# A change to a kernel

A Trainium2 kernel in Tile. Each change is traced through the code before it is run; then its result is given, and at the end why.

## The inputs

From the reference program:

~~~python
D_MODEL = 1024
BATCH = 1
SEQ = 256
DEPTH = 2
D_POOL = D_MODEL // 2
POOL_WINDOWS = (2, 4, 8, 16)
N_POOL_GROUPS = len(POOL_WINDOWS)
POOL_GROUP = D_POOL // N_POOL_GROUPS
D_ATTN = D_MODEL // 2
HEAD_DIM = 64
N_HEADS = D_ATTN // HEAD_DIM
DILATED_PATTERNS = ((128, 1), (512, 4), (2048, 16))
Q_BLOCK = 128
D_IN = D_POOL + 3 * D_ATTN
D_FF = 2816
N_EXPERTS = 8
TOP_K = 2
D_FF_EXPERT = 3584
EPS = 1e-6
N_DENSE = (DEPTH + 1) // 2
N_MOE = DEPTH // 2
kernel_name = "hybrid_pool_dilated_attn_moe_block"
_drawn_inputs = setup_inputs
def setup_inputs(seed: int = 0) -> dict:
    key = jax.random.key(seed)
    ks = jax.random.split(key, 20)
    f32 = jnp.float32
    nrm = lambda k, shape, fan_in: jax.random.normal(k, shape, f32) * (fan_in ** -0.5)
    gain = lambda k, shape: 1.0 + 0.05 * jax.random.normal(k, shape, f32)
    return {
        "x": jax.random.normal(ks[0], (BATCH, SEQ, D_MODEL), f32),
        "norm_mix": gain(ks[1], (DEPTH, D_MODEL)),
        "w_in": nrm(ks[2], (DEPTH, D_MODEL, D_IN), D_MODEL),
        "w_pool": nrm(ks[3], (DEPTH, N_POOL_GROUPS, POOL_GROUP, POOL_GROUP), POOL_GROUP),
        "pool_scale": gain(ks[4], (DEPTH, D_POOL)),
        "attn_gain": gain(ks[5], (DEPTH, D_ATTN)),
        "w_out": nrm(ks[6], (DEPTH, D_MODEL, D_MODEL), D_MODEL),
        "norm_ffn": gain(ks[7], (DEPTH, D_MODEL)),
        "ffn_wg": nrm(ks[8], (N_DENSE, D_MODEL, D_FF), D_MODEL),
        "ffn_wu": nrm(ks[9], (N_DENSE, D_MODEL, D_FF), D_MODEL),
        "ffn_wd": nrm(ks[10], (N_DENSE, D_FF, D_MODEL), D_FF),
        "w_router": nrm(ks[11], (N_MOE, D_MODEL, N_EXPERTS), D_MODEL),
        "moe_wg": nrm(ks[12], (N_MOE, N_EXPERTS, D_MODEL, D_FF_EXPERT), D_MODEL),
        "moe_wu": nrm(ks[13], (N_MOE, N_EXPERTS, D_MODEL, D_FF_EXPERT), D_MODEL),
        "moe_wd": nrm(ks[14], (N_MOE, N_EXPERTS, D_FF_EXPERT, D_MODEL), D_FF_EXPERT),
        "final_norm": gain(ks[15], (D_MODEL,)),
    }
def setup_inputs(seed=0):
    import zlib
    import numpy as np
    out = dict(_drawn_inputs(seed))
    spreads = {}
    factors = {}
    for name, (base, spread) in spreads.items():
        noise = np.random.default_rng([zlib.crc32(name.encode()), seed]).standard_normal(out[name].shape)
        drawn = base * np.exp(spread * noise) if base else spread * noise
        out[name] = __import__('jax').numpy.asarray(drawn.astype(out[name].dtype))
    for name, factor in factors.items():
        out[name] = (out[name] * factor).astype(out[name].dtype)
    return out
~~~

## The kernel

This version passes the check below. Parts that the changes do not touch are left out, as marked.

~~~python
from contextlib import ExitStack
import numpy as np
import concourse.bass as bass
import concourse.tile as tile
from concourse import mybir
from concourse.bass import ds
from concourse._compat import with_exitstack
F32 = mybir.dt.float32
F32R = mybir.dt.float32r
BF16 = mybir.dt.bfloat16
I32 = mybir.dt.int32
AF = mybir.ActivationFunctionType
ALU = mybir.AluOpType
EngineType = mybir.EngineType
AX = mybir.AxisListType
P = 128
SEQ = 256
NT = 2
D = 1024
NK = 8
DEPTH = 2
NH = 8
HD = 64
NG = 4
D_FF = 2816
NFU = D_FF // 256
NE = 8
D_FFE = 3584
NC_E = D_FFE // 512
EPS = 1e-6
NEG = -1e30
PIECE = 2048
VROW = NH * 65 + 64
PAD = 16
HALF = PIECE // 2
RAW_BUFS = 9
MORE_BUFS = 3
SPLIT_BUFS = 4
LOOKAHEAD = 2
NO = NE - 1
NN = 3
HP = P // 2
WIDE_AHEAD = 3
G_MIX = 0
G_FFN = 16
G_POOL = 32
G_ATTN = 40
G_END = 48
C_ID = 0
C_GAIN = 128
C_CT = C_GAIN + G_END
C_BIAS = C_CT + 384
C_INV = C_BIAS + 384
C_TRI = C_INV + 64
C_TIE = C_TRI + 128
C_FIN = C_CT
C_IOTA = C_FIN + D
C_END = C_IOTA + 128
@with_exitstack
def hybrid_kernel(ctx: ExitStack, tc: tile.TileContext, x_d, cst_d, fin_d, router_d,
                  wpool_d, win_d, wout_d, ffn_d, moe_d, out_d):
    nc = tc.nc
    const = ctx.enter_context(tc.tile_pool(name="const", bufs=1))
    ring = ctx.enter_context(tc.tile_pool(name="ring", bufs=RAW_BUFS))
    small = ctx.enter_context(tc.tile_pool(name="small", bufs=2))
    work = ctx.enter_context(tc.tile_pool(name="work", bufs=2))
    ps = ctx.enter_context(tc.tile_pool(name="ps", bufs=2, space=bass.MemoryType.PSUM))
    xs = const.tile([P, NT, D], F32, name="xs")
    cst = const.tile([P, C_END], F32, name="cst")
    router = const.tile([P, NK, NE], F32, name="router")
    nc.scalar.dma_start(cst[:, 0:C_CT], cst_d[:, 0:C_CT])
    nc.sync.dma_start(xs[:, 0, :], x_d[0:P, :])
    gains = cst[:, C_GAIN:C_GAIN + G_END]
    ident = cst[:, C_ID:C_ID + P]
    junk = const.tile([P, 512], BF16, name="junk")
    half = const.tile([P, 1], F32, name="half")
# ... lines 77 to 80 left out
    def nm(s):
        uid[0] += 1
        return f"{s}_{uid[0]}"
    def bank(tag, bufs):
        return ps.tile([P, 512], F32, tag=tag, name=nm("ps" + tag), bufs=bufs)
    def bank_a():
        return bank("A", 4)
    def bank_s():
        return bank("S", 2)
    def bank_t():
        return bank("T", 2)
    more = []
    turn = [0]
    def raw_tile():
        i = turn[0]
        turn[0] += 1
        if more and i % (RAW_BUFS + MORE_BUFS) >= RAW_BUFS:
            return more[0].tile([P, PIECE], F32, tag="more", name=nm("raw"), bufs=MORE_BUFS)
        return ring.tile([P, PIECE], F32, tag="raw", name=nm("raw"), bufs=RAW_BUFS)
    class Split:
        def __init__(self, src, whole=True, dmas=1):
            self.raw = raw_tile()
            n = PIECE // dmas
            for i in range(dmas):
                nc.sync.dma_start(self.raw[:, i * n:(i + 1) * n], src[..., i * n:(i + 1) * n])
            self.parts = [None, None]
            if whole:
                for i in range(2):
                    self.part(i)
        def part(self, i):
            hi = ring.tile([P, HALF], F32R, tag="hi", name=nm("hi"), bufs=SPLIT_BUFS)
            lo = ring.tile([P, HALF], F32R, tag="lo", name=nm("lo"), bufs=SPLIT_BUFS)
            v = self.raw[:, i * HALF:(i + 1) * HALF]
            nc.scalar.activation(hi, v, AF.Copy)
            nc.vector.tensor_tensor(lo, v, hi.bitcast(F32), op=ALU.subtract)
            self.parts[i] = (hi, lo)
        def at(self, c0, n):
            i, c = divmod(c0, HALF)
            return tuple(v[:, c:c + n] for v in self.parts[i])
    stage = Split
    def mm3(out, x, w, first, last, x_moves=False):
        for i, (a, b) in enumerate(((x[0], w[0]), (x[1], w[0]), (x[0], w[1]))):
            lhs, rhs = (b, a) if x_moves else (a, b)
            nc.tensor.matmul(out, lhs, rhs, start=first and i == 0, stop=last and i == 2)
    def sumsq(ss, i, src, n):
        nc.scalar.activation(junk, src, AF.Square, scale=n ** -0.5, accum_out=ss[:, i:i + 1])
    def rstd_to(out, ss, parts):
        mean = small.tile([P, 1], F32, tag="mean", name=nm("mean"), bufs=4)
        if parts == 2:
            nc.vector.tensor_scalar(mean, ss[:, 0:1], ss[:, 1:2], EPS, op0=ALU.add, op1=ALU.add)
        else:
            nc.vector.tensor_scalar(mean, ss[:, 0:1], EPS, None, op0=ALU.add)
        nc.gpsimd.tensor_tensor(out, mean, half, op=ALU.pow)
    def new_ss():
        return small.tile([P, 2], F32, tag="ss", name=nm("ss"), bufs=4)
    def split_evac(*parts):
        for hi, lo, src, g in parts:
            if g is None:
                nc.scalar.activation(hi, src, AF.Copy)
            else:
                nc.scalar.activation(hi, src, AF.Copy, scale=g)
        for hi, lo, src, g in parts:
            if g is None:
                nc.vector.tensor_tensor(lo, src, hi.bitcast(F32), op=ALU.subtract)
            else:
                nc.vector.scalar_tensor_tensor(lo, src, g, hi.bitcast(F32), op0=ALU.mult, op1=ALU.subtract)
    def gain(base, k):
        return gains[:, base + k:base + k + 1]
    def turned(src, nk, hi, lo, k0, t, gbase):
        for kb in range(0, nk, 4):
            pt = bank_t()
            for k in range(4):
                nc.tensor.transpose(pt[:, k * P:(k + 1) * P], src[:, (kb + k) * P:(kb + k + 1) * P], ident)
            for k in range(4):
                split_evac((hi[:, k0 + kb + k, t * P:(t + 1) * P], lo[:, k0 + kb + k, t * P:(t + 1) * P],
                            pt[:, k * P:(k + 1) * P], gain(gbase, kb + k)))
    class Norm:
        def __init__(self):
            self.r = small.tile([P, NT], F32, tag="r", name=nm("r"), bufs=2)
        def of(self, t):
            return self.r[:, t:t + 1]
        def add(self, t, acc, prev):
            for nb in range(2):
                v = xs[:, t, nb * 512:(nb + 1) * 512]
                if prev is None:
                    nc.vector.tensor_tensor(v, v, acc[nb, t], op=ALU.add)
                else:
                    nc.vector.scalar_tensor_tensor(v, acc[nb, t], prev.of(t), v, op0=ALU.mult, op1=ALU.add)
        def stats(self, t):
            ss = new_ss()
            for nb in range(2):
                sumsq(ss, nb, xs[:, t, nb * 512:(nb + 1) * 512], D)
            rstd_to(self.of(t), ss, 2)
        def spread(self, pool):
            bank = bank_t()
            one = pool.tile([P, P], F32, tag="one", name=nm("one"), bufs=1)
            nc.gpsimd.memset(one, 1.0)
            for t in range(NT):
                diag = pool.tile([P, P], F32, tag="diag", name=nm("diag"), bufs=2)
                nc.vector.tensor_scalar(diag, ident, self.of(t), None, op0=ALU.mult)
                nc.tensor.matmul(bank[:, t * P:(t + 1) * P], one, diag, start=True, stop=True)
            bc = pool.tile([P, SEQ], F32, tag="rbc", name=nm("rbc"), bufs=1)
            nc.vector.tensor_copy(bc, bank[:, 0:SEQ])
            return bc.unsqueeze(1).to_broadcast([P, 2, SEQ])
    def tok(hi, lo, k, t):
        return hi[:, k, t * P:(t + 1) * P], lo[:, k, t * P:(t + 1) * P]
    def hpair(pool):
        return (pool.tile([P, NK, SEQ], F32R, tag="hh", name=nm("hh"), bufs=2),
                pool.tile([P, NK, SEQ], F32R, tag="hl", name=nm("hl"), bufs=2))
    def mixer(l, pool, norm, hh, hl, early=None):
        wpool = pool.tile([P, NG, P], F32, tag="wpool", name=nm("wpool"), bufs=1)
        va = pool.tile([P, NT, VROW], F32, tag="va", name=nm("va"), bufs=1)
        nc.gpsimd.memset(va, 1.0)
        up = pool.tile([P, NG, PAD + SEQ], F32, tag="up", name=nm("up"), bufs=1)
        nc.gpsimd.memset(up[:, :, 0:PAD], 0.0)
        qT = pool.tile([P, 4, SEQ], F32, tag="qT", name=nm("qT"), bufs=1)
        kT = pool.tile([P, 4, SEQ], F32, tag="kT", name=nm("kT"), bufs=1)
        def proj_t(piece, evac):
            w = stage(win_d[l, piece])
            pb = bank_a()
            for cb in range(2):
                for k in range(NK):
                    mm3(pb[:, cb * 256:(cb + 1) * 256], (hh[:, k, :], hl[:, k, :]), w.at(k * 256 + cb * P, P),
                        k == 0, k == NK - 1, x_moves=True)
            evac(pb.rearrange("p (c t) -> p c t", c=2))
        def scores(h):
# ... lines 207 to 213 left out
            m = small.tile([P, 2], F32, tag="m", name=nm("m"), bufs=4)
            nc.vector.tensor_reduce(m[:, 0:1], sb[:, 0:128], axis=AX.X, op=ALU.max)
            nc.vector.tensor_reduce(m[:, 1:2], sb[:, 128:384], axis=AX.X, op=ALU.max)
            nm_ = small.tile([P, 2], F32, tag="nm", name=nm("nm"), bufs=4)
            nc.vector.tensor_tensor(nm_, m, negr, op=ALU.mult)
            p = pool.tile([P, 512], F32, tag="p", name=nm("p"), bufs=4)
# ... lines 220 to 235 left out
        identb = pool.tile([P, P], BF16, tag="identb", name=nm("identb"), bufs=1)
        nc.vector.tensor_copy(identb, ident)
        biasb = pool.tile([P, 384], BF16, tag="biasb", name=nm("biasb"), bufs=1)
        nc.vector.tensor_copy(biasb, cst[:, C_BIAS:C_BIAS + 384])
        negr = small.tile([P, NT], F32, tag="negr", name=nm("negr"), bufs=2)
# ... lines 241 to 248 left out
        y = [pool.tile([P, D], F32, tag="xn", name=nm("y"), bufs=2) for t in range(NT)]
        for h in range(NH):
# ... lines 251 to 254 left out
            pm = pool.tile([P, 384], F32, tag="pm", name=nm("pm"), bufs=2)
# ... lines 256 to 260 left out
            rd = small.tile([P, 2], F32, tag="rd", name=nm("rd"), bufs=4)
# ... lines 262 to 268 left out
        def y_part(k0, t, src, gbase):
            part = y[t][:, k0 * P:k0 * P + 512]
            ss = new_ss()
            sumsq(ss, 0, src, 512)
            r = small.tile([P, 1], F32, tag="ry", name=nm("ry"), bufs=4)
            rstd_to(r, ss, 1)
            nc.vector.tensor_scalar(part, src, r, None, op0=ALU.mult)
            turned(part, 4, yh, yl, k0, t, gbase)
        for g2 in range(2):
# ... lines 278 to 280 left out
            for step in range(2 * g2 + 2):
# ... lines 282 to 284 left out
                nxt = pool.tile([P, 2, PAD + SEQ], F32, tag=f"win{step % 2}", name=nm("win"), bufs=1)
# ... lines 286 to 292 left out
                head = pool.tile([P, PAD], F32, tag="head", name=nm("head"), bufs=2)
# ... lines 294 to 301 left out
        def out_proj(kh, nb, t, w):
            for k in range(4):
                kk = 4 * kh + k
                mm3(acc[nb, t], tok(yh, yl, kk, t), w.at(k * 512, 512), kk == 4, kk == 3)
# ... lines 306 to 311 left out
        for nb in range(2):
# ... lines 313 to 317 left out
    def dense_ffn(l, i, pool, norm, hh, hl):
        acc = {(nb, t): bank_a() for t in range(NT) for nb in range(2)}
        def gated(a, ub):
            nc.vector.tensor_tensor(a, a, ub, op=ALU.mult)
            return a
        def a_tile(n):
            return work.tile([P, 512], F32, tag="a", name=nm("a"), bufs=2)[:, 0:n]
        def parted(a):
            ah = pool.tile([P, 512], F32R, tag="p", name=nm("ah"), bufs=4)
            al = pool.tile([P, 512], F32R, tag="p", name=nm("al"), bufs=4)
            split_evac((ah, al, a, None))
            return ah, al
# ... lines 330 to 360 left out
        def down_part(j, parts, w, t):
            for kk in range(2):
                c = kk * 256 + t * P
                for nb in range(2):
                    mm3(acc[nb, t], (parts[0][:, c:c + P], parts[1][:, c:c + P]), w.at(kk * D + nb * 512, 512),
                        j == 0 and kk == 0, j == NFU - 1 and kk == 1)
# ... lines 367 to 376 left out
        last = [(NFU - 2 + n, (prev, parts)[n], stage(ffn_d[i, NFU - 2 + n, 2])) for n in range(2)]
        return acc, lambda t: [down_part(j, p, w, t) for j, p, w in last]
    def handover(pool, gbase, acc=None, close=None, prev=None):
        norm = Norm()
        hh, hl = hpair(pool)
        for t in range(NT):
            if close is not None:
                close(t)
                norm.add(t, acc, prev)
            turned(xs[:, t, :], NK, hh, hl, 0, t, gbase)
            norm.stats(t)
        return norm, hh, hl
    def moe(l, pool, acc, close):
        hnh = pool.tile([P, NT, D], F32R, tag="hnh", name="hnh", bufs=1)
        hnl = pool.tile([P, NT, D], F32R, tag="hnl", name="hnl", bufs=1)
        logits = pool.tile([P, NT, NE], F32, tag="logits", name="logits", bufs=1)
        sel = pool.tile([P, NT, NE], BF16, tag="sel", name="sel", bufs=1)
        tie = cst[:, C_TIE:C_TIE + 64].rearrange("p (e j) -> p e j", j=NE)
        norm = Norm()
        grouter = pool.tile([P, NK, NE], F32, tag="grouter", name="grouter", bufs=1)
        nc.vector.tensor_tensor(grouter, router, gains[:, G_FFN + l * NK:G_FFN + (l + 1) * NK].unsqueeze(2)
                                .to_broadcast([P, NK, NE]), op=ALU.mult)
        trib = pool.tile([P, P], BF16, tag="trib", name="trib", bufs=1)
        nc.gpsimd.tensor_copy(trib, cst[:, C_TRI:C_TRI + P])
        oneb = pool.tile([P, P], BF16, tag="oneb", name="oneb", bufs=1)
        nc.gpsimd.memset(oneb, 1.0)
        def route(t):
            xn = xs[:, t, :]
            lb = bank_s()
            for kb in range(0, NK, 4):
                pt = bank_t()
                for k in range(4):
                    nc.tensor.transpose(pt[:, k * P:(k + 1) * P], xn[:, (kb + k) * P:(kb + k + 1) * P], ident)
                hk = work.tile([P, 512], F32, tag="a", name=nm("hk"), bufs=2)
                if kb:
                    nc.vector.tensor_copy(hk, pt)
                else:
                    nc.scalar.activation(hk, pt, AF.Copy)
                for k in range(4):
                    nc.tensor.matmul(lb[0:NE, 0:P], grouter[:, kb + k, :], hk[:, k * P:(k + 1) * P],
                                     start=kb + k == 0, stop=kb + k == NK - 1)
            norm.stats(t)
            lt = pool.tile([NE, P], F32, tag="lt", name=nm("lt"), bufs=2)
            nc.vector.tensor_copy(lt, lb[0:NE, 0:P])
            lb2 = bank_s()
            nc.tensor.transpose(lb2[:, 0:NE], lt, ident[0:NE, 0:NE])
            nc.vector.tensor_scalar(logits[:, t, :], lb2[:, 0:NE], norm.of(t), None, op0=ALU.mult)
            shape = [P, NE, NE]
            l_e = logits[:, t, :].unsqueeze(2).to_broadcast(shape)
            l_j = logits[:, t, :].unsqueeze(1).to_broadcast(shape)
            gt = pool.tile(shape, F32, tag="gt", name=nm("gt"), bufs=2)
            eq = pool.tile(shape, F32, tag="eq", name=nm("eq"), bufs=2)
            nc.vector.tensor_tensor(eq, l_j, l_e, op=ALU.is_equal)
            nc.vector.tensor_tensor(gt, l_j, l_e, op=ALU.is_gt)
            nc.vector.tensor_tensor(eq, eq, tie, op=ALU.mult)
            nc.vector.tensor_tensor(gt, gt, eq, op=ALU.add)
            rank = pool.tile([P, NE], F32, tag="rank", name=nm("rank"), bufs=2)
            nc.vector.tensor_reduce(rank, gt, axis=AX.X, op=ALU.add)
            nc.vector.tensor_scalar(sel[:, t, :], rank, 1.5, None, op0=ALU.is_lt)
            split_evac((hnh[:, t, :], hnl[:, t, :], xn, None))
        for t in range(NT):
            close(t)
            norm.add(t, acc, None)
            route(t)
        cb = bank_s()
        nc.tensor.matmul(cb[:, 0:8], trib, sel[:, 0, :], start=True, stop=True)
        nc.tensor.matmul(cb[:, 8:16], oneb, sel[:, 0, :], start=True, stop=False)
        nc.tensor.matmul(cb[:, 8:16], trib, sel[:, 1, :], start=False, stop=True)
        slot = pool.tile([P, NT, NE], F32, tag="slot", name="slot", bufs=1)
        nc.vector.tensor_tensor(slot, sel, cb[:, 0:16].rearrange("p (t e) -> p t e", e=NE), op=ALU.mult)
        class Group:
            def __init__(self, wide, narrow=None):
                self.wide, self.narrow = wide, narrow
                self.n = P if narrow is None else P + HP
                self.pm = pool.tile([P, NT, 2 * P], F32R, tag="pm", name=nm("pm"), bufs=2)
                self.rslot = pool.tile([P, 2], F32, tag="rslot", name=nm("rslot"), bufs=3)
                self.banks = {}
                wide.group, wide.col = self, 0
                wide.xg = [pool.tile([P, NK, P], F32R, tag=tag, name=nm(tag), bufs=2) for tag in ("xh", "xl")]
                if narrow is not None:
                    narrow.group, narrow.col = self, 1
                    narrow.xg = pool.tile([P, NK, HP], F32, tag="xs", name=nm("xn"), bufs=2)
            def mask(self, i):
                t, col = i % NT, i // NT
                if col == 0:
                    nc.vector.tensor_scalar(self.pm[:, t, 0:P], cst[:, C_IOTA:C_IOTA + P], self.wide.slot_col(t),
                                            None, op0=ALU.is_equal)
                elif self.narrow is not None:
                    nc.vector.tensor_scalar(self.pm[:, t, P:2 * P].rearrange("p (b s) -> p b s", b=2),
                                            cst[:, C_IOTA:C_IOTA + HP].unsqueeze(1).to_broadcast([P, 2, HP]),
                                            self.narrow.slot_col(t), None, op0=ALU.is_equal)
            def gather(self, j):
                bank = self.banks[j] = bank_t()
                for i in range(2):
                    k = 2 * j + i
                    n = 0
                    for part in (hnh, hnl):
                        for t in range(NT):
                            nc.tensor.matmul(bank[:, i * 256:i * 256 + self.n], part[:, t, k * P:(k + 1) * P],
                                             self.pm[:, t, 0:self.n], start=n == 0, stop=n == 3)
                            n += 1
            def evac(self, j):
                bank = self.banks.pop(j)
                parts = []
                for i in range(2):
                    k = 2 * j + i
                    g = gain(G_FFN + l * NK, k)
                    parts.append((self.wide.xg[0][:, k, :], self.wide.xg[1][:, k, :], bank[:, i * 256:i * 256 + P], g))
                    if self.narrow is not None:
                        nc.scalar.activation(self.narrow.xg[:, k, :], bank[:, i * 256 + P:i * 256 + P + HP], AF.Copy,
                                             scale=g)
                split_evac(*parts)
            def gather_scale(self):
                self.rb = bank_t()
                for col in range(1 if self.narrow is None else 2):
                    for t in range(NT):
                        nc.tensor.matmul(self.rb[:, col:col + 1], self.pm[:, t, col * P:(col + 1) * P].bitcast(F32),
                                         norm.of(t), start=t == 0, stop=t == NT - 1)
            def evac_scale(self):
                n = 1 if self.narrow is None else 2
                nc.vector.tensor_copy(self.rslot[:, 0:n], self.rb[:, 0:n])
        class Job:
            def __init__(self, src, slot_col, gate_col):
                self.src, self.slot_col, self.gate_col = src, slot_col, gate_col
                self.y = None
                self.banks = {}
            def scale(self):
                return self.group.rslot[:, self.col:self.col + 1]
            def turn_mask(self):
                self.tb = bank_t()
                for t in range(NT):
                    nc.tensor.transpose(self.tb[:, t * P:(t + 1) * P],
                                        self.group.pm[:, t, self.col * P:(self.col + 1) * P].bitcast(F32), ident)
            def evac_mask(self):
                self.pT = pool.tile([P, NT * P], F32R, tag=self.kind + "pT", name=nm("pT"), bufs=1)
                nc.scalar.activation(self.pT, self.tb[:, 0:NT * P], AF.Copy)
            def evac_y(self, nb):
                yh = pool.tile([P, 512], F32R, tag="ah", name=nm("yh"), bufs=2)
                yl = pool.tile([P, 512], F32R, tag="al", name=nm("yl"), bufs=2)
                split_evac((yh, yl, self.y[nb], None))
                self.yp[nb] = yh, yl
            def add(self, nb, t):
                xv = xs[:, t, nb * 512:(nb + 1) * 512]
                nc.vector.scalar_tensor_tensor(xv, self.banks.pop((nb, t)), self.gate_col(t), xv, op0=ALU.mult, op1=ALU.add)
        class Wide(Job):
            kind = "w"
            splits = True
            def start(self):
                self.y = [bank_s() for nb in range(2)]
                self.yp = {}
            def evac(self, nb):
                self.evac_y(nb)
            def scatter(self, nb, t):
                b = self.banks[nb, t] = bank_s()
                for i in range(2):
                    nc.tensor.matmul(b, self.pT[:, t * P:(t + 1) * P], self.yp[nb][i], start=i == 0, stop=i == 1)
        class Narrow(Job):
            kind = "n"
            splits = False
            def start(self):
                self.y = [bank_a()]
                self.yp = {}
            def evac(self, nb):
                if nb == 0:
                    self.evac_y(0)
            def scatter(self, nb, t):
                b = self.banks[nb, t] = bank_a()
                rows = slice(nb * HP, (nb + 1) * HP)
                for i in range(2):
                    nc.tensor.matmul(b, self.pT[rows, t * P:(t + 1) * P], self.yp[0][i][rows, :], start=i == 0, stop=i == 1)
        class Chunk:
            def __init__(self, job, c):
                self.job, self.c = job, c
                self.n = 512 if job.splits else 256
            def silu(self):
                self.a = work.tile([P, 512], F32, tag="a", name=nm("a"), bufs=2)[:, 0:self.n]
                nc.scalar.activation(self.a, self.g[:, 0:self.n], AF.Silu, scale=self.job.scale())
            def gate_up(self):
                nc.vector.tensor_tensor(self.a, self.a, self.u[:, 0:self.n], op=ALU.mult)
            def turn(self):
                self.tb = bank_t()
                for j in range(self.n // P):
                    nc.tensor.transpose(self.tb[:, j * P:(j + 1) * P], self.a[:, j * P:(j + 1) * P], ident)
            def evac(self):
                if self.job.splits:
                    self.ah = pool.tile([P, 512], F32R, tag="ah", name=nm("ah"), bufs=2)
                    self.al = pool.tile([P, 512], F32R, tag="al", name=nm("al"), bufs=2)
                    split_evac((self.ah, self.al, self.tb, None))
                else:
                    self.aT = pool.tile([P, 256], F32, tag="aT", name=nm("aT"), bufs=1)
                    nc.vector.tensor_copy(self.aT, self.tb[:, 0:256])
            def up(self, kind, h, w):
                if h == 0:
                    setattr(self, kind, bank_a())
                bank = getattr(self, kind)
                for i in range(2):
                    k = 2 * h + i
                    if self.job.splits:
                        mm3(bank, tuple(v[:, k, :] for v in self.job.xg), tuple(v[:, i * 512:(i + 1) * 512] for v in w),
                            k == 0, k == NK - 1)
                    else:
                        for half in range(2):
                            c = i * 512 + half * 256
                            nc.tensor.matmul(bank[half * HP:(half + 1) * HP, 0:256], self.job.xg[:, k, :], w[:, c:c + 256],
                                             start=k == 0, stop=k == NK - 1)
            def down(self, h, w):
# ... lines 583 to 596 left out
        def run(items, gathers):
# ... lines 598 to 606 left out
            before, after = {}, {}
            def at(s, f, *a):
                before.setdefault(s, []).append((f, a))
            def then(s, f, *a):
                after.setdefault(s, []).append((f, a))
            for n, ch in enumerate(chunks):
                b, nx, job = base[n], base[n + 1], ch.job
                final = n == len(chunks) - 1
                if ch.c == 3:
                    then(b + 1, job.turn_mask)
                    at(b + 2, job.evac_mask)
                at(b + 4, ch.silu)
                at(b + 8, ch.gate_up)
                if final:
                    then(b + 9, ch.turn)
                    at(b + 10, ch.evac)
                else:
                    then(nx + 3, ch.turn)
                    at(nx + 5, ch.evac)
                if ch.c == NC_E - 1 and not final:
                    e0 = base[n + 2]
                    for i in range(4):
                        nb, t = divmod(i, 2)
                        if t == 0:
                            at(e0 + 2 * nb, job.evac, nb)
                        then(e0 + 1 + i, job.scatter, nb, t)
                        at(e0 + 3 + i, job.add, nb, t)
                if (job, ch.c) in gathers:
                    make = gathers[job, ch.c]
                    made = []
                    for i in range(4):
                        at(b + i, lambda i=i, made=made, make=make: (made or made.append(make()), made[0].mask(i)))
                    for j in range(4):
                        then(b + 7 + j, lambda j=j, made=made: made[0].gather(j))
                        at(b + 8 + j, lambda j=j, made=made: made[0].evac(j))
                    then(b + 11, lambda made=made: made[0].gather_scale())
                    at(b + 12, lambda made=made: made[0].evac_scale())
            pieces = {}
            def fetch(s):
                kind, n, h = steps[s]
                if h % 2 == 0:
                    i = {"g": 0, "u": 2, "d": 4}[kind] + h // 2
                    pieces[s] = pieces[s + 1] = Split(chunks[n].job.src(chunks[n].c, i), whole=False)
                if chunks[n].job.splits:
                    pieces[s].part(h % 2)
            for s in range(LOOKAHEAD):
                fetch(s)
            for s in range(max(end, *before, *after) + 1):
# ... lines 655 to 658 left out
                if s < end:
                    kind, n, h = steps[s]
                    piece = pieces.pop(s)
                    if chunks[n].job.splits:
                        w = piece.parts[h % 2]
                    else:
                        w = piece.raw[:, h % 2 * HALF:(h % 2 + 1) * HALF]
                    if kind == "d":
                        chunks[n].down(h, w)
                    else:
                        chunks[n].up(kind, h, w)
                for f, a in after.get(s, ()):
                    f(*a)
            job = chunks[-1].job
            for nb in range(2):
                job.evac(nb)
            for t in range(NT):
                for nb in range(2):
                    job.scatter(nb, t)
                    job.add(nb, t)
                final_stats(t)
        first = Wide(lambda c, i: moe_d[0, c, i], lambda t: slot[:, t, 0:1], lambda t: gate[:, t, 0:1])
        g0 = Group(first)
        for i in range(NT):
            g0.mask(i)
        for j in range(NK // 2):
            g0.gather(j)
            g0.evac(j)
        g0.gather_scale()
        g0.evac_scale()
        nb_ = bank_t()
        for t in range(NT):
            nc.tensor.matmul(nb_[:, 0:NE], oneb, sel[:, t, :], start=t == 0, stop=t == NT - 1)
        counts = pool.tile([P, NE], F32, tag="counts", name="counts", bufs=1)
        nc.vector.tensor_copy(counts, nb_[:, 0:NE])
        shape7 = [P, NO, NO]
        c_e = counts[:, 1:NE].unsqueeze(2).to_broadcast(shape7)
        c_j = counts[:, 1:NE].unsqueeze(1).to_broadcast(shape7)
        less = pool.tile(shape7, F32, tag="less", name="less", bufs=1)
        same = pool.tile(shape7, F32, tag="same", name="same", bufs=1)
        nc.vector.tensor_tensor(less, c_j, c_e, op=ALU.is_lt)
        nc.vector.tensor_tensor(same, c_j, c_e, op=ALU.is_equal)
        nc.vector.tensor_tensor(same, same, tie[:, 1:NE, 1:NE], op=ALU.mult)
        nc.vector.tensor_tensor(less, less, same, op=ALU.add)
        order = pool.tile([P, NO], F32, tag="order", name="order", bufs=1)
        nc.vector.tensor_reduce(order, less, axis=AX.X, op=ALU.add)
        iota0 = pool.tile([P, NO], F32, tag="iota0", name="iota0", bufs=1)
        nc.vector.tensor_scalar(iota0, cst[:, C_IOTA:C_IOTA + NO], -1.0, None, op0=ALU.add)
        place = pool.tile(shape7, F32, tag="place", name="place", bufs=1)
        nc.vector.tensor_tensor(place, order.unsqueeze(1).to_broadcast(shape7), iota0.unsqueeze(2).to_broadcast(shape7),
                                op=ALU.is_equal)
        def placed(out, v):
            tmp = pool.tile(shape7, F32, tag="placed", name=nm("placed"), bufs=2)
            nc.vector.tensor_tensor(tmp, place, v.unsqueeze(1).to_broadcast(shape7), op=ALU.mult)
            nc.vector.tensor_reduce(out, tmp, axis=AX.X, op=ALU.add)
        which = pool.tile([P, NO], F32, tag="which", name="which", bufs=1)
        placed(which, cst[:, C_IOTA:C_IOTA + NO])
        which_i = pool.tile([P, NO], I32, tag="which_i", name="which_i", bufs=1)
        nc.vector.tensor_copy(which_i, which)
        slot_o = pool.tile([P, NT, NO], F32, tag="slot_o", name="slot_o", bufs=1)
        for t in range(NT):
            placed(slot_o[:, t, :], slot[:, t, 1:NE])
        gate = pool.tile([P, NT, NE], F32, tag="gate", name="gate", bufs=1)
        mx = pool.tile([P, NT], F32, tag="mx", name="mx", bufs=1)
        nc.vector.tensor_reduce(mx, logits, axis=AX.X, op=ALU.max)
        dif = pool.tile([P, NT, NE], F32, tag="dif", name="dif", bufs=1)
        nc.vector.tensor_tensor(dif, logits, mx.unsqueeze(2).to_broadcast([P, NT, NE]), op=ALU.subtract)
        nc.scalar.activation(dif, dif, AF.Exp)
        nc.vector.tensor_tensor(dif, dif, sel, op=ALU.mult)
        den = pool.tile([P, NT], F32, tag="den", name="den", bufs=1)
        nc.vector.tensor_reduce(den, dif, axis=AX.X, op=ALU.add)
        rden = pool.tile([P, NT], F32, tag="rden", name="rden", bufs=1)
        nc.vector.reciprocal(rden, den)
        nc.vector.tensor_tensor(rden, rden, norm.r, op=ALU.mult)
        nc.vector.tensor_tensor(gate, dif, rden.unsqueeze(2).to_broadcast([P, NT, NE]), op=ALU.mult)
        gate_o = pool.tile([P, NT, NO], F32, tag="gate_o", name="gate_o", bufs=1)
        for t in range(NT):
            placed(gate_o[:, t, :], gate[:, t, 1:NE])
        room = pool.tile([P, NE], F32, tag="room", name="room", bufs=1)
        nc.vector.memset(room[:, 0:1], float(P))
        nc.vector.tensor_scalar(room[:, 1:NE], order, NN - 0.5, float(HP - P), op0=ALU.is_lt, op1=ALU.mult)
        nc.vector.tensor_scalar(room[:, 1:NE], room[:, 1:NE], float(P), None, op0=ALU.add)
        for t in range(NT):
# ... lines 742 to 744 left out
        most = pool.tile([P, 1], F32, tag="most", name="most", bufs=1)
        nc.vector.tensor_reduce(most, counts, axis=AX.X, op=ALU.max)
        most_i = pool.tile([P, 1], I32, tag="most_i", name="most_i", bufs=1)
        nc.vector.tensor_copy(most_i, most)
        nc.gpsimd.dma_start(fin, fin_d.partition_broadcast(P))
        def ordered(kind, r):
            held = []
            def src(c, i):
                if not held:
                    held.append(nc.values_load(which_i[0:1, r:r + 1], engines=[EngineType.SP], min_val=1, max_val=NE - 1,
                                               skip_runtime_bounds_check_because="the place of one of seven experts"))
                return moe_d[ds(held[0], 1), c, i].rearrange("a p d -> p (a d)")
            return kind(src, lambda t: slot_o[:, t, r:r + 1], lambda t: gate_o[:, t, r:r + 1])
        narrow = [ordered(Narrow, r) for r in range(NN)]
        wide = [first] + [ordered(Wide, r) for r in range(NN, NO)]
        wc = [(job, c) for job in wide for c in range(NC_E)]
# ... lines 761 to 768 left out
        for m in range(2, len(wide)):
            gathers[wide[m - 1], 3] = lambda m=m: Group(wide[m], narrow[m - 1] if m <= NN else None)
        with tc.manual_schedule(engines={EngineType.PE, EngineType.DVE, EngineType.Activation}):
            run(items, gathers)
        n_most = nc.values_load(most_i[0:1, 0:1], min_val=0, max_val=SEQ,
                                skip_runtime_bounds_check_because="a count of the 256 tokens")
        with tc.If(n_most > 0):
            nc.vector.tensor_scalar(slot[:, :, 0], slot[:, :, 0], float(P), None, op0=ALU.subtract)
            with tc.For_i(0, NE) as e:
                cnt = small.tile([P, 1], I32, tag="cnt", name="cnt")
                nc.vector.tensor_copy(cnt, counts[:, ds(e, 1)])
                n_e = nc.values_load(cnt[0:1, 0:1], min_val=0, max_val=SEQ,
                                     skip_runtime_bounds_check_because="a count of the 256 tokens")
                with tc.If(n_e > 0):
                    sg_ = small.tile([P, 2, NT], F32, tag="slot_gate", name="slot_gate")
                    for t in range(NT):
                        nc.vector.tensor_copy(sg_[:, 0, t:t + 1], slot[:, t, ds(e, 1)])
                        nc.vector.tensor_copy(sg_[:, 1, t:t + 1], gate[:, t, ds(e, 1)])
                    job = Wide(lambda c, i: moe_d[ds(e, 1), c, i].rearrange("a p d -> p (a d)"),
                               lambda t: sg_[:, 0, t:t + 1], lambda t: sg_[:, 1, t:t + 1])
                    over = Group(job)
                    for i in range(NT):
                        over.mask(i)
                    for j in range(NK // 2):
                        over.gather(j)
                        over.evac(j)
                    over.gather_scale()
                    over.evac_scale()
                    run([(job, c) for c in range(NC_E)], {})
            for t in range(NT):
                final_stats(t)
    fin = cst[:, C_FIN:C_FIN + D]
    rfin = const.tile([P, NT], F32, name="rfin")
    def final_stats(t):
        ss = new_ss()
        for nb in range(2):
            sumsq(ss, nb, xs[:, t, nb * 512:(nb + 1) * 512], D)
        rstd_to(rfin[:, t:t + 1], ss, 2)
    with tc.tile_pool(name="dense", bufs=2) as pool:
        early = [stage(win_d[0, 0], dmas=2)]
        nc.sync.dma_start(xs[:, 1, :], x_d[P:SEQ, :])
        early.append(stage(win_d[0, 1], dmas=2))
        norm, *h = handover(pool, G_MIX)
        acc, close = mixer(0, pool, norm, *h, early)
        norm, *h = handover(pool, G_FFN, acc, close)
        acc, close = dense_ffn(0, 0, pool, norm, *h)
        norm, *h = handover(pool, G_MIX + NK, acc, close, norm)
        acc, close = mixer(1, pool, norm, *h)
    with tc.tile_pool(name="moe", bufs=2, reuse_waits="tile") as pool, \
            tc.tile_pool(name="more", bufs=MORE_BUFS, reuse_waits="tile") as extra:
        more.append(extra)
        moe(1, pool, acc, close)
    with tc.tile_pool(name="fin", bufs=4) as pool:
        for t in range(NT):
            for nb in range(2):
                cols = slice(nb * 512, (nb + 1) * 512)
                o = pool.tile([P, 512], F32, tag="o", name=nm("o"))
# ... lines 826 to 828 left out
def _constants():
    c = np.zeros((P, C_END), np.float32)
    i = np.arange(P)
    c[:, C_ID:C_ID + P] = np.eye(P)
    def mult(q, k):
        d = q - k
        n = (d <= 128).astype(np.int64) + (d % 4 == 0) + (d % 16 == 0)
        return np.where(d >= 0, n, 0)
# ... lines 837 to 847 left out
def _by_k(w, k0, nk, c0, ncol):
    return w[k0 * P:(k0 + nk) * P, c0:c0 + ncol].reshape(nk, P, ncol).transpose(1, 0, 2).reshape(P, nk * ncol)
# ... lines 850 to 870 left out
    moe = np.empty((NE, NC_E, 6, P, PIECE), np.float32)
# ... lines 872 to 890 left out
def kernel(**inputs):
# ... lines 892 to 895 left out
    for name, v in _layout(inputs).items():
        v = np.ascontiguousarray(v)
        arrays[f"in_{name}"] = v
        args.append(nc.dram_tensor(f"in_{name}", v.shape, mybir.dt.from_np(v.dtype), kind="ExternalInput").ap())
    args.append(nc.dram_tensor("out", (SEQ, D), F32, kind="ExternalOutput").ap())
# ... lines 901 to 905 left out
~~~

## The check

Each version is built for the chip and then run in the instruction-level simulator with its race detector on. The run must end, and the outputs must be finite and agree with the reference within bounds. A version can fail by a data race, a semaphore race, a deadlock, NaN or inf, wrong values, a read of memory that it has not written, or a refusal by the build. The simulator fills memory that was never written with NaN and refuses most reads of bytes that still belong to an earlier tile. Tile gives a tile its slot at its first write; tiles of one tag take their slots in the order in which the code first writes them, while other ready work may be reordered; a deadlock over slots is found when the kernel is built.

## Change 1, to the kernel above

~~~diff
--- before.py
+++ after.py
@@ -37,6 +37,7 @@
 MORE_BUFS = 3
 SPLIT_BUFS = 4
 LOOKAHEAD = 2
+WARM = 4, 5, 5
 NO = NE - 1
 NN = 3
 HP = P // 2
@@ -90,6 +91,7 @@
     def bank_t():
         return bank("T", 2)
     more = []
+    oneb = None
     turn = [0]
     def raw_tile():
         i = turn[0]
@@ -154,6 +156,9 @@
             for k in range(4):
                 split_evac((hi[:, k0 + kb + k, t * P:(t + 1) * P], lo[:, k0 + kb + k, t * P:(t + 1) * P],
                             pt[:, k * P:(k + 1) * P], gain(gbase, kb + k)))
+    def idle(bank, n):
+        for _ in range(n):
+            nc.tensor.matmul(bank[:, P:512], oneb, oneb.unsqueeze(1).to_broadcast([P, 3, P]), start=True, stop=True)
     class Norm:
         def __init__(self):
             self.r = small.tile([P, NT], F32, tag="r", name=nm("r"), bufs=2)
@@ -396,6 +401,7 @@
         grouter = pool.tile([P, NK, NE], F32, tag="grouter", name="grouter", bufs=1)
         nc.vector.tensor_tensor(grouter, router, gains[:, G_FFN + l * NK:G_FFN + (l + 1) * NK].unsqueeze(2)
                                 .to_broadcast([P, NK, NE]), op=ALU.mult)
+        nonlocal oneb
         trib = pool.tile([P, P], BF16, tag="trib", name="trib", bufs=1)
         nc.gpsimd.tensor_copy(trib, cst[:, C_TRI:C_TRI + P])
         oneb = pool.tile([P, P], BF16, tag="oneb", name="oneb", bufs=1)
@@ -413,14 +419,12 @@
                 else:
                     nc.scalar.activation(hk, pt, AF.Copy)
                 for k in range(4):
-                    nc.tensor.matmul(lb[0:NE, 0:P], grouter[:, kb + k, :], hk[:, k * P:(k + 1) * P],
+                    nc.tensor.matmul(lb[:, 0:NE], hk[:, k * P:(k + 1) * P], grouter[:, kb + k, :],
                                      start=kb + k == 0, stop=kb + k == NK - 1)
             norm.stats(t)
-            lt = pool.tile([NE, P], F32, tag="lt", name=nm("lt"), bufs=2)
-            nc.vector.tensor_copy(lt, lb[0:NE, 0:P])
-            lb2 = bank_s()
-            nc.tensor.transpose(lb2[:, 0:NE], lt, ident[0:NE, 0:NE])
-            nc.vector.tensor_scalar(logits[:, t, :], lb2[:, 0:NE], norm.of(t), None, op0=ALU.mult)
+            nc.vector.tensor_scalar(logits[:, t, :], lb[:, 0:NE], norm.of(t), None, op0=ALU.mult)
+            if t:
+                idle(lb, WARM[0])
             shape = [P, NE, NE]
             l_e = logits[:, t, :].unsqueeze(2).to_broadcast(shape)
             l_j = logits[:, t, :].unsqueeze(1).to_broadcast(shape)
@@ -433,15 +437,17 @@
             rank = pool.tile([P, NE], F32, tag="rank", name=nm("rank"), bufs=2)
             nc.vector.tensor_reduce(rank, gt, axis=AX.X, op=ALU.add)
             nc.vector.tensor_scalar(sel[:, t, :], rank, 1.5, None, op0=ALU.is_lt)
-            split_evac((hnh[:, t, :], hnl[:, t, :], xn, None))
+            split_evac((hnh[:, t, :], hnl[:, t, :], xn, norm.of(t)))
         for t in range(NT):
             close(t)
             norm.add(t, acc, None)
             route(t)
         cb = bank_s()
         nc.tensor.matmul(cb[:, 0:8], trib, sel[:, 0, :], start=True, stop=True)
+        idle(cb, WARM[1])
         nc.tensor.matmul(cb[:, 8:16], oneb, sel[:, 0, :], start=True, stop=False)
         nc.tensor.matmul(cb[:, 8:16], trib, sel[:, 1, :], start=False, stop=True)
+        idle(cb, WARM[2])
         slot = pool.tile([P, NT, NE], F32, tag="slot", name="slot", bufs=1)
         nc.vector.tensor_tensor(slot, sel, cb[:, 0:16].rearrange("p (t e) -> p t e", e=NE), op=ALU.mult)
         class Group:
@@ -449,7 +455,6 @@
                 self.wide, self.narrow = wide, narrow
                 self.n = P if narrow is None else P + HP
                 self.pm = pool.tile([P, NT, 2 * P], F32R, tag="pm", name=nm("pm"), bufs=2)
-                self.rslot = pool.tile([P, 2], F32, tag="rslot", name=nm("rslot"), bufs=3)
                 self.banks = {}
                 wide.group, wide.col = self, 0
                 wide.xg = [pool.tile([P, NK, P], F32R, tag=tag, name=nm(tag), bufs=2) for tag in ("xh", "xl")]
@@ -486,22 +491,11 @@
                         nc.scalar.activation(self.narrow.xg[:, k, :], bank[:, i * 256 + P:i * 256 + P + HP], AF.Copy,
                                              scale=g)
                 split_evac(*parts)
-            def gather_scale(self):
-                self.rb = bank_t()
-                for col in range(1 if self.narrow is None else 2):
-                    for t in range(NT):
-                        nc.tensor.matmul(self.rb[:, col:col + 1], self.pm[:, t, col * P:(col + 1) * P].bitcast(F32),
-                                         norm.of(t), start=t == 0, stop=t == NT - 1)
-            def evac_scale(self):
-                n = 1 if self.narrow is None else 2
-                nc.vector.tensor_copy(self.rslot[:, 0:n], self.rb[:, 0:n])
         class Job:
             def __init__(self, src, slot_col, gate_col):
                 self.src, self.slot_col, self.gate_col = src, slot_col, gate_col
                 self.y = None
                 self.banks = {}
-            def scale(self):
-                return self.group.rslot[:, self.col:self.col + 1]
             def turn_mask(self):
                 self.tb = bank_t()
                 for t in range(NT):
@@ -550,7 +544,7 @@
                 self.n = 512 if job.splits else 256
             def silu(self):
                 self.a = work.tile([P, 512], F32, tag="a", name=nm("a"), bufs=2)[:, 0:self.n]
-                nc.scalar.activation(self.a, self.g[:, 0:self.n], AF.Silu, scale=self.job.scale())
+                nc.scalar.activation(self.a, self.g[:, 0:self.n], AF.Silu)
             def gate_up(self):
                 nc.vector.tensor_tensor(self.a, self.a, self.u[:, 0:self.n], op=ALU.mult)
             def turn(self):
@@ -621,15 +615,20 @@
                     then(b + 9, ch.turn)
                     at(b + 10, ch.evac)
                 else:
-                    then(nx + 3, ch.turn)
-                    at(nx + 5, ch.evac)
+                    then(nx - 1, ch.turn)
+                    at(nx + 1, ch.evac)
                 if ch.c == NC_E - 1 and not final:
                     e0 = base[n + 2]
                     for i in range(4):
-                        nb, t = divmod(i, 2)
-                        if t == 0:
-                            at(e0 + 2 * nb, job.evac, nb)
-                        then(e0 + 1 + i, job.scatter, nb, t)
+                        if job.splits:
+                            nb, t = divmod(i, 2)
+                            s = e0 + 1 + i
+                        else:
+                            t, nb = divmod(i, 2)
+                            s = e0 + 2 + t
+                        if i % 2 == 0:
+                            at(e0 + i, job.evac, i // 2)
+                        then(s, job.scatter, nb, t)
                         at(e0 + 3 + i, job.add, nb, t)
                 if (job, ch.c) in gathers:
                     make = gathers[job, ch.c]
@@ -639,8 +638,6 @@
                     for j in range(4):
                         then(b + 7 + j, lambda j=j, made=made: made[0].gather(j))
                         at(b + 8 + j, lambda j=j, made=made: made[0].evac(j))
-                    then(b + 11, lambda made=made: made[0].gather_scale())
-                    at(b + 12, lambda made=made: made[0].evac_scale())
             pieces = {}
             def fetch(s):
                 kind, n, h = steps[s]
@@ -684,8 +681,6 @@
         for j in range(NK // 2):
             g0.gather(j)
             g0.evac(j)
-        g0.gather_scale()
-        g0.evac_scale()
         nb_ = bank_t()
         for t in range(NT):
             nc.tensor.matmul(nb_[:, 0:NE], oneb, sel[:, t, :], start=t == 0, stop=t == NT - 1)
@@ -729,7 +724,6 @@
         nc.vector.tensor_reduce(den, dif, axis=AX.X, op=ALU.add)
         rden = pool.tile([P, NT], F32, tag="rden", name="rden", bufs=1)
         nc.vector.reciprocal(rden, den)
-        nc.vector.tensor_tensor(rden, rden, norm.r, op=ALU.mult)
         nc.vector.tensor_tensor(gate, dif, rden.unsqueeze(2).to_broadcast([P, NT, NE]), op=ALU.mult)
         gate_o = pool.tile([P, NT, NO], F32, tag="gate_o", name="gate_o", bufs=1)
         for t in range(NT):
@@ -792,8 +786,6 @@
                     for j in range(NK // 2):
                         over.gather(j)
                         over.evac(j)
-                    over.gather_scale()
-                    over.evac_scale()
                     run([(job, c) for c in range(NC_E)], {})
             for t in range(NT):
                 final_stats(t)
~~~

### Trace

1. The hunks, in order.
   - `WARM`, `oneb = None`, and `idle`, which writes `bank[:, P:512]` on the tensor engine.
   - `nonlocal oneb` in `moe`.
   - Router matmul with operands swapped; `lt` and `lb2` gone; `idle(lb, 4)` when t is 1.
   - `hnh/hnl` now scaled by `norm.of(t)`; `idle(cb, 5)` twice.
   - `rslot`, `gather_scale`, `evac_scale`, `scale()` and the `norm.r` factor of the gate gone; Silu without scale.
   - `turn` moves from after `nx + 3` to after `nx - 1`; chunk `evac` from `nx + 5` to `nx + 1` (tags T, a, ah, al).
   - Narrow scatter order changed (tag A).

2. Is `oneb` bound when `idle` reads it? `moe` declares it nonlocal before any use, and the enclosing function binds `oneb = None`. `nc.gpsimd.memset(oneb, 1.0)` is written before `route` runs, so Tile orders the read. The operands are bf16 in SBUF: 128 stationary columns, 3×128 = 384 moving columns, and 384 fp32 outputs inside one bank. Whether the builder compares a 2-D output with a 3-D moving operand by shape is not shown.

3. Does `idle` destroy a sum? The Trainium skill's PSUM page says that a starting matmul clears the written bits of the whole bank on the quadrants it writes, not its data. In `lb` the group has ended and DVE has its read of `lb[:, 0:NE]` recorded before the idles. In `cb` the first idles come after the closed group 0:8. Group 8:16 then starts and accumulates with nothing between its two matmuls, and the last idles follow it. Columns 0:16 are never overwritten. Closed.

4. Router shapes: stationary `hk` slice [128 d, 128 tokens], moving `grouter` [128 d, 8], output [128 tokens, 8]. That equals the old result after its transpose. `logits` then multiplies by `norm.of(t)`, written by `norm.stats(t)` just before. Correct.

5. Is the norm applied once? Both g and u now come from x·r. Formerly Silu got r through `rslot`, and u's r came through `rden * norm.r`; both are gone. `split_evac` with g scales both hi and lo by a [P,1] fp32 operand in SBUF, and `hnh`'s gain still comes at the gather's evacuation. Every printed user of `rslot` and of `scale()` is removed. Closed.

6. Now the schedule. Lines 598-606, which build `steps` and `base`, are left out, but the hooks constrain them. `silu` at b+4 needs g in b..b+3. `gate_up` at b+8 needs u in b+4..b+7. A job's y is evacuated from `base[n + 2]`, and the old chunk evacuation stood at `nx + 5`, so down(n) lies in the tail of unit n+1, at nx+8..nx+11. A middle unit has 12 steps. Turn after nx-1 = b+11 then follows `gate_up` at b+8.

7. First unit: what can fill steps 8..11 of chunk 0? No earlier chunk exists to bring down, so `base[1]` = 8 by this layout. Then `turn` runs after step 7, while `gate_up` runs before step 8. The transposes would read silu(g) without u, giving finite wrong values in the first 512 features of expert 0. Before the change, turn was after 11. This is a strong suspicion resting on the inferred `base`.

8. T banks (2). Gather 3 is allocated after b+10 and evacuated before step b+11; `turn` allocates after b+11. `turn_mask` comes after b+1, when the previous turn has been evacuated before b+1. Closed.

9. Narrow scatters on tag A (4 banks). After e0+2 there are g and two scatter banks; after e0+3 two more are wanted. The fourth scatter needs a bank freed by `add` of (0,0), issued before step e0+3, which depends only on its own scatter. `u` at e0+4 can take the bank freed by the add of (1,0), issued before that step. Closed.

10. Tags `ah`/`al` (2 slots each) at the end of a wide job. Let n be its last chunk, e0 = `base[n + 2]`, and chunk n+1 also wide. The old order of first writes was yh0 at e0, yh1 at e0+2, then chunk n+1's `ah` at `nx + 5` = e0+5. The new order is yh0 at e0, chunk n+1's `ah` at e0+1, yh1 at e0+2. Chunk n+1's pair is held until its down at e0+8 and later. So yh1 can only take yh0's slot.

11. When is yh0 free? Its last reader is scatter (0,1), issued after step e0+2. That scatter takes `bank_s()`, 2 slots. y0 and y1 held both; y0's went to scatter (0,0) after e0+1. The next S slot comes from y1, freed by `evac(1)`, or from scatter (0,0), freed by `add(0, 0)` at e0+3.

12. Does either come free?
   - `evac(1)` is the very write waiting for yh0's slot: ACT's hi waits for scatter (0,1).
   - `add(0, 0)` on DVE stands behind `evac(1)`'s lo subtraction, which waits for hi. `tc.manual_schedule` covers PE, DVE and Activation, so the written order stands; the skill's PSUM page calls the VectorE and ScalarE queues strict FIFO.
   - The cycle closes: evac(1) → yh0 → scatter (0,1) → S slot → evac(1) or the add behind it.

    In the old order yh1 took the second slot at once, so `evac(1)` freed y1 before scatter (0,1).

13. Does a wide chunk follow a wide job's last chunk? The items order (761-768) is left out. There are 35 wide and 21 narrow chunks. Narrow m-1 is gathered with wide m during wide m-1's chunk 3, and `WIDE_AHEAD = 3`. If narrow k follows wide chunk k+3, narrows end after wide chunk 23, and the passage from wide chunk 27 to 28 is wide to wide. If narrows start only after wide chunk 7, the passage from 6 to 7 is. Only a spread with a narrow at all four passages would escape. If a narrow follows, it uses `aT`, and yh0, yh1 fit two slots.

14. Forecast by order. The slot cycle of steps 10-12 would be met when the kernel is built, before any value exists; it needs one wide-to-wide passage, which the counts make likely. Behind it stands step 7, finite wrong values from the first chunk, should the build go through. The norm and idle changes are sound by the printed lines. A deadlock is the likeliest first failure.

Verdict before the run: it deadlocks (chance of passing: 8 in 100).

### Result

The version deadlocked.

~~~text
DeadlockException: Deadlock detected!
Tile yh_1647_8433 (needed by I-8435, InstActivation from kernel.py::141) is waiting for a slot of tag 'ah' of pool 'moe' (bufs=2); all of that tag's slots are held by ah_1643_8420, yh_1640_8411.
Tile psS_1649_8441 (needed by I-8442, InstMatmult from kernel.py::526) is waiting for a slot of tag 'S' of pool 'ps' (bufs=2); all of that tag's slots are held by psS_1346_7120, psS_1645_8428.
Tile raw_1696_8643 (needed by I-8644, InstDMACopy from kernel.py::107) is waiting for a slot of tag 'raw' of pool 'ring' (bufs=9); all of that tag's slots are held by raw_1639_8409, raw_1660_8489, raw_1667_8514, raw_1673_8539, raw_1680_8564, raw_1685_8586, raw_1692_8611, raw_1693_8625, raw_1694_8632.
If the tiles on a line above must be live at the same time, raise bufs= for their tag or give some of them another tag.
  line 893, in kernel: with tile.TileContext(nc) as tc:
~~~

## Trying a fix

Steps 10 to 12 found it. `yh_1647` is the second `yh`; `yh_1640` and `ah_1643` hold tag `ah`. `psS_1649` is scatter (0,1)'s bank; the `raw` line likely follows. The repair delays that `ah` only at wide-to-wide passages, and mends step 7's turn.

~~~diff
--- before.py
+++ after.py
@@ -616,6 +616,7 @@
                     at(b + 10, ch.evac)
                 else:
-                    then(nx - 1, ch.turn)
-                    at(nx + 1, ch.evac)
+                    then(b + 11, ch.turn)
+                    late = n > 0 and job.splits and chunks[n - 1].job.splits and chunks[n - 1].c == NC_E - 1
+                    at(b + (17 if late else 13), ch.evac)
                 if ch.c == NC_E - 1 and not final:
                     e0 = base[n + 2]
~~~

At a wide-to-wide passage both `yh` pairs are written before the chunk's `ah`, so evac(1) frees its S bank and the cycle opens. The delayed chunk keeps one T bank six steps, which leaves one for `turn_mask`. In a likely twelve-step unit `b + 11` equals `nx - 1`, while chunk 0 turns after its `gate_up`. No space is added. The left-out step layout, and values never yet checked, remain the risk. Chance of passing: 80 in 100.

The patched version passed the check.

The run confirms that the patched order builds and passes the check; it was not run on a chip. The patch cures the slot cycle. It gives up the earlier `ah` evacuation at wide-to-wide passages, where one T bank is held longer. The mend of chunk 0's turn rests on left-out lines, as does the twelve-step unit of the forecast, and no run tested that hunk alone. Raising `bufs=` for `ah` and `al` would be another place to mend it; no run tried it, and whether the space is there is not shown.

## Why change 1 failed

The rule that decides the case is Tile's: tiles of one tag are first written in the code's order, and a slot is free only after its tile's last use. The message bears it out. Before the change `at(nx + 5, ch.evac)` put the chunk's `ah` after both `yh` pairs at such a passage, so `evac(1)` never waited for a scatter and the scatters found their banks.

On a chip. The build stops while the instructions are being ordered, so no program exists and nothing reaches a chip.

The trace in hindsight. No run contradicted steps 10 to 12, which decided the case. The result settles the doubt of step 13: a wide-to-wide passage is met, though which one is not shown. Steps 6, 7 and 13 rested on left-out lines: `base[1]` = 8, down in the tail of the next unit, and the order of the items. The second fault, step 7, was never reached in the failing version, and the patched version would avoid it by turning after `b + 11`; its pass does not prove that inference. The router, norm and idle changes of steps 2 to 5 stand in the patched version.

To carry over. When an evacuation is moved earlier in a manual schedule, list the first writes of its tag around each job boundary, and check that a tile held longer does not leave a later writer only the slot whose last reader needs the bank that this writer must free.
